# A change to a kernel

A Trainium2 kernel in raw Bass. Each change is traced through the code before it is run; then its result is given, and at the end why.

## The inputs

From the reference program:

~~~python
D_MODEL = 1024
BATCH = 1
SEQ = 1024
DEPTH = 1
DEC_BATCH = 1
DEC_SEQ = 32
PAST_LEN = 128
CHUNK = 64
D_POOL = 512
N_POOL_GROUPS = 4
POOL_GROUP = D_POOL // N_POOL_GROUPS
POOL_WINDOWS = (2, 4, 8, 16)
POOL_HIST = max(POOL_WINDOWS) - 1
D_CONV = 512
CONV_WIDTH = 31
CONV_HIST = CONV_WIDTH - 1
N_EXPERT_GROUPS = 4
EXPERTS_PER_GROUP = 8
TOP_K_INNER = 2
D_EXPERT = 256
IN_COLS = D_POOL + 2 * D_CONV + 2 * D_MODEL
RMS_EPS = 1e-6
LN_EPS = 1e-5
kernel_name = "gated_pool_conformer_hiermoe_stream"
_drawn_inputs = setup_inputs
def setup_inputs(seed: int = 0) -> dict:
    key = jax.random.key(seed)
    ks = jax.random.split(key, 24)
    n = lambda k, s, sc: jax.random.normal(k, s, jnp.float32) * sc
    G, E, F = N_EXPERT_GROUPS, EXPERTS_PER_GROUP, D_EXPERT
    return {
        'x_prompt': n(ks[0], (BATCH, SEQ, D_MODEL), 1.0),
        'x_sample': n(ks[1], (DEC_BATCH, DEC_SEQ, D_MODEL), 1.0),
        'state_pool': n(ks[2], (DEPTH, DEC_BATCH, POOL_HIST, D_POOL), 1.0),
        'state_conv': n(ks[3], (DEPTH, DEC_BATCH, CONV_HIST, D_CONV), 0.5),
        'g_mix': 1.0 + n(ks[4], (DEPTH, D_MODEL), 0.05),
        'w_in': n(ks[5], (DEPTH, D_MODEL, IN_COLS), D_MODEL ** -0.5),
        'w_pool_grp': n(ks[6], (DEPTH, N_POOL_GROUPS, POOL_GROUP, POOL_GROUP), POOL_GROUP ** -0.5),
        'pool_scale': 1.0 + n(ks[7], (DEPTH, D_POOL), 0.1),
        'w_pool_out': n(ks[8], (DEPTH, D_POOL, D_MODEL), D_POOL ** -0.5),
        'w_dw': n(ks[9], (DEPTH, CONV_WIDTH, D_CONV), CONV_WIDTH ** -0.5),
        'b_dw': n(ks[10], (DEPTH, D_CONV), 0.02),
        'ln_g': 1.0 + n(ks[11], (DEPTH, D_CONV), 0.05),
        'ln_b': n(ks[12], (DEPTH, D_CONV), 0.02),
        'w_conv_out': n(ks[13], (DEPTH, D_CONV, D_MODEL), D_CONV ** -0.5),
        'w_out': n(ks[14], (DEPTH, D_MODEL, D_MODEL), D_MODEL ** -0.5),
        'g_ffn': 1.0 + n(ks[15], (DEPTH, D_MODEL), 0.05),
        'w_rg': n(ks[16], (DEPTH, D_MODEL, G), D_MODEL ** -0.5),
        'b_rg': n(ks[17], (DEPTH, G), 0.01),
        'w_re': n(ks[18], (DEPTH, D_MODEL, G * E), D_MODEL ** -0.5),
        'b_re': n(ks[19], (DEPTH, G * E), 0.01),
        'w_gate': n(ks[20], (DEPTH, G, E, D_MODEL, F), D_MODEL ** -0.5),
        'w_up': n(ks[21], (DEPTH, G, E, D_MODEL, F), D_MODEL ** -0.5),
        'w_down': n(ks[22], (DEPTH, G, E, F, D_MODEL), F ** -0.5),
        'g_final': 1.0 + n(ks[23], (D_MODEL,), 0.05),
    }
def setup_inputs(seed=0):
    import zlib
    import numpy as np
    out = dict(_drawn_inputs(seed))
    spreads = {}
    factors = {'ln_b': 4.574, 'b_re': 3.455, 'b_rg': 5.94}
    for name, (base, spread) in spreads.items():
        noise = np.random.default_rng([zlib.crc32(name.encode()), seed]).standard_normal(out[name].shape)
        drawn = base * np.exp(spread * noise) if base else spread * noise
        out[name] = __import__('jax').numpy.asarray(drawn.astype(out[name].dtype))
    for name, factor in factors.items():
        out[name] = (out[name] * factor).astype(out[name].dtype)
    return out
~~~

## The kernel

This version passes the check below. Parts that the changes do not touch are left out, as marked.

~~~python
from contextlib import ExitStack
import concourse.bass as bass
from concourse import mybir
ACT = mybir.ActivationFunctionType
ALU = mybir.AluOpType
AX = mybir.AxisListType
F32 = mybir.dt.float32
F32R = mybir.dt.float32r
BF16 = mybir.dt.bfloat16
U32 = mybir.dt.uint32
I32 = mybir.dt.int32
P = 128
D = 1024
KD = D // P
SEQ = 1024
DEC = 32
LN_W = 272
T = SEQ + DEC
TILES = (T + P - 1) // P
LAST = T - (TILES - 1) * P
# ... lines 21 to 25 left out
GR = D_POOL // P
# ... lines 27 to 29 left out
UW = PH + SEQ + PH + DEC
VW = HIST + SEQ + HIST + DEC
CWID = SEQ + HIST + DEC
G = 4
E = 8
GE = G * E
F = 256
KF = F // P
NR = G + GE
CAP = 104
# ... lines 40 to 45 stand in the diff
    with ExitStack() as ctx:
        def sem(name):
            return ctx.enter_context(nc.semaphore(name))
# ... lines 49 to 54 left out
        def at(name, shape, dt, offset):
            return nc.alloc_sbuf_tensor_at(name, shape, dt, offset=offset)
        def small(name, shape, dt=F32):
# ... lines 58 to 61 left out
        HT = KD * T
        r_h = region((2 * HT + P - DEC) * 4)
        r_m = region(max(KD * T, TILES * D) * 4)
        r_uv = region(GR * (UW + VW) * 4)
        r_yp = region(2 * GR * T * 4)
        r_w = region(6 * KD * P * 4)
        r_s = region(2 * T * 4)
# ... lines 69 to 72 left out
        U = at("U", [P, GR, UW], F32, r_m)
# ... lines 74 to 101 left out
        x1 = at("x1", [P, TILES, D], F32, r_m)
        S = at("S", [P, 2, T], F32, r_s)
# ... lines 104 to 114 left out
        ident = small("ident", [P, P])
# ... lines 116 to 120 left out
        sumsq = small("sumsq", [P, TILES])
        rstd = small("rstd", [P, TILES])
        eps_rms = small("eps_rms", [P, 1])
        h2 = at("h2", [P, 2, D], F32, r_w)
        h2T = at("h2T", [P, 2, KD, P], F32, r_w + 8192)
# ... lines 126 to 131 stand in the diff
            if start is not None:
                cur[0] = start
            n = 2 if dt is BF16 else 4
            for v in shape[1:]:
                n *= v
            o = cur[0]
            cur[0] += (n + 31) // 32 * 32
            return at(name, shape, dt, o)
        tri = const("tri", [P, P], start=r_wo)
        io_i = const("io_i", [P, GE], I32)
        io = const("io", [P, GE])
        thr = const("thr", [P, PASSES - 1])
        tri_b = const("tri_b", [P, P], BF16)
        one_b = const("one_b", [P, P], BF16)
        row_i = const("row_i", [P, TILES], I32)
# ... lines 147 to 181 stand in the diff
        X = at("X", [P, 4, D], F32, r_h + 49152)
        Y = [at(f"Y{u}", [P, D], F32, o) for u, o in enumerate((r_uv + 24576, r_uv + 28672, r_s + 4352, r_wo))]
        XT = at("XT", [P, 2, KD, P], F32, r_yp + 24576)
        where = at("where", [P, 2, TILES, CAP], BF16, r_yp + 24576)
        sg = at("sg", [P, 2, KF, P], F32, r_w)
        AT_hi = at("AT_hi", [P, 2, KF, P], F32R, r_w + 2048)
# ... lines 188 to 193 stand in the diff
        wts = const("wts", [P, TILES, 2], start=r_h + 65536)
        g_idx = const("g_idx", [P, GE])
# ... lines 196 to 202 stand in the diff
        assert cur[0] <= r_m
        g_fin_b = at("g_fin_b", [P, D], F32, r_w + 16384)
# ... lines 205 to 207 left out
        ps = ctx.enter_context(nc.psum_tensor("ps", [P, 8, 512], F32))
# ... lines 209 to 262 left out
        s_o = sem("s_o")
        s_xr = [sem("s_xr0"), sem("s_xr1")]
        s_res = sem("s_res")
        s_rc = sem("s_rc")
        s_sq2 = sem("s_sq2")
        s_std2 = sem("s_std2")
        s_rs2 = sem("s_rs2")
        s_h2 = sem("s_h2")
        s_h2st = [sem("s_h2st0"), sem("s_h2st1")]
        s_h2T = sem("s_h2T")
        s_h2c = sem("s_h2c")
        s_lg = sem("s_lg")
        s_rt = sem("s_rt")
        s_ra = sem("s_ra")
        s_re = sem("s_re")
# ... lines 278 to 284 stand in the diff
        s_where = sem("s_where")
        s_rows = sem("s_rows")
        s_prep = sem("s_prep")
        s_tx = sem("s_tx")
# ... lines 289 to 295 left out
        s_dnhi = sem("s_dnhi")
        s_dnlo = sem("s_dnlo")
        s_down = sem("s_down")
        s_yA = sem("s_yA")
# ... lines 300 to 308 left out
        s_tri = sem("s_tri")
        s_ct = sem("s_ct")
        s_wl = [sem(f"s_wl{u}") for u in range(WB)]
# ... lines 312 to 319 left out
        def wait(eng, s, v):
            if not isinstance(v, int) or v > 0:
                eng.wait_ge(s, v)
# ... lines 323 to 331 left out
        def rounds(eng, one):
# ... lines 333 to 335 left out
            with eng.If(n > 1):
# ... lines 337 to 342 stand in the diff
            if a < SEQ:
# ... lines 344 to 349 left out
        def turned(t, q, n):
            bank = (2 * t if t < 3 else 6) + q
# ... lines 352 to 399 left out
        w_co_v = I["w_conv_out"][0].rearrange("(k p) m -> p k m", p=P)
        w_out_v = I["w_out"][0].rearrange("(k p) m -> p k m", p=P)
# ... lines 402 to 407 stand in the diff
                s, K = slot_of(m), depth(m)
# ... lines 409 to 413 left out
            def residual_load(n):
                h, t = divmod(n, TILES)
                src, rows = x_rows(t)
# ... lines 417 to 458 left out
            sp.wait_ge(s_mm, mm_count(LAST_CO, 2))
# ... lines 460 to 472 stand in the diff
                dst = O["y_prompt"][0, t * P:(t + 1) * P, :] if t < TILES - 1 else O["y_sample"][0]
                sp.wait_ge(s_fo, i + 1)
                sp.dma_start(dst, x1[0:n, t, :]).then_inc(s_out, 16)
# ... lines 476 to 478 left out
            def load(e, it, u, part=None):
                parts = ((gate_v, wgu[u][:, 0], s_gu), (up_v, wgu[u][:, 1], s_gu), (down_v, wdn[u][:], s_down))
# ... lines 481 to 527 left out
        def _(pool):
# ... lines 529 to 539 left out
            done = [0]
            def link(op):
                done[0] += 1
                op.then_inc(s_tr, 1)
                pool.wait_ge(s_tr, done[0])
            pool.wait_ge(s_ylo, len(GRP))
            link(pool.memset(tri[:], 1.0))
# ... lines 547 to 553 stand in the diff
                           base=0, channel_multiplier=0))
            pool.tensor_copy(io[:], io_i[:])
            pool.tensor_copy(tri_b[:], tri[:])
            pool.memset(one_b[:], 1.0)
            pool.tensor_copy(row_hi[:], row_i[:])
# ... lines 559 to 567 stand in the diff
            pool.wait_ge(s_ct, 1)
# ... lines 569 to 599 left out
        def _(act):
# ... lines 601 to 751 left out
            def h2_turned(t):
                n = P if t < TILES - 1 else LAST
                act.wait_ge(s_h2T, t + 1)
                wait(act, s_lg, t - 1)
                for q in range(2):
# ... lines 757 to 776 stand in the diff
            act.activation(ex[:], ex[:], ACT.Exp).then_inc(s_re, 1)
            def x_turned(it, b):
                act.wait_ge(s_tx, it + 1)
                wait(act, s_gu, it - 1)
                act.activation(XT[:, b, 0:4, 0:CAP], ps[:, 0, :].rearrange("p (c t) -> p c t", c=4)[:, :, 0:CAP], ACT.Copy).then_inc(s_xtA, 1)
            def y_out(it, u, uses):
# ... lines 783 to 791 stand in the diff
                if not (isinstance(i, int) and i == GE // WB - 1 and u == WB - 1):
# ... lines 793 to 803 stand in the diff
                y_out(p * GE + GE - 1, WB - 1, (p + 1) * (GE // WB) - 1)
            rounds(act, one)
            act.activation(den[:, 0:1], eps_rms[:], ACT.Sqrt)
            for i, t in enumerate(TAIL):
                n = P if t < TILES - 1 else LAST
                act.wait_ge(s_fa, i + 1)
                wait(act, s_fq, i - 1)
                act.activation(sq3[0:n, i % 2, :], x1[0:n, t, :], ACT.Square, accum_out=sumsq[0:n, t:t + 1]).then_inc(s_fq, 1)
                act.wait_ge(s_fq, i + 1)
                act.activation(rstd[0:n, t:t + 1], sumsq[0:n, t:t + 1], ACT.Sqrt, scale=1.0 / D,
                               bias=eps_rms[0:n, :]).then_inc(s_fs, 1)
        @block.vector
        def _(dve):
# ... lines 817 to 1051 left out
            for c in range(CHUNKS):
# ... lines 1053 to 1071 stand in the diff
                dve.wait_ge(s_o, n + 1)
                dve.wait_ge(s_xr[n % 2], 16 * (n // 2 + 1))
                dve.tensor_tensor(x1[0:rows, t, h * 512:(h + 1) * 512], xr[0:rows, n % 2, :], ps[0:rows, n % 4, :],
# ... lines 1075 to 1133 stand in the diff
                chain(dve.tensor_tensor(ge8[:], nmax[:].to_broadcast((P, PASSES - 1)), thr[:], ALU.is_gt))
                chain(dve.tensor_reduce(np_f[:], ge8[:], AX.X, ALU.add))
                dve.tensor_scalar(np_i[:], np_f[:], 1.0, None, ALU.add).then_inc(s_np, 1)
                dve.wait_ge(s_h2st[0], 16 * ((TILES + 1) // 2))
                dve.wait_ge(s_h2st[1], 16 * (TILES // 2))
# ... lines 1139 to 1146 left out
            def x_turned(it, b):
                dve.wait_ge(s_tx, it + 1)
                wait(dve, s_gu, it - 1)
                dve.tensor_copy(XT[:, b, 4:8, 0:CAP], ps[:, 1, :].rearrange("p (c t) -> p c t", c=4)[:, :, 0:CAP]).then_inc(s_xtD, 1)
            def column(ap, e):
                return ap[0:CAP, e:e + 1] if isinstance(e, int) else ap[0:CAP, bass.ds(e, 1)]
            def g_column(e, u):
                dve.tensor_copy(g_now[0:CAP, u:u + 1], column(g_idx, e)).then_inc(s_gc, 1)
            def y_out(it, u, uses, e):
                dve.wait_ge(s_down, it + 1)
# ... lines 1157 to 1167 stand in the diff
                dve.tensor_tensor(AT[:, :, 0:CAP], sg[:, b, :, 0:CAP],
                                  ps[:, 2 + b, KF * CAP:2 * KF * CAP].rearrange("p (c t) -> p c t", c=KF),
                                  ALU.mult).then_inc(s_prod, 1)
                dve.wait_ge(s_prod, it + 1)
                dve.tensor_copy(AT_hi[:, b, :, 0:CAP], AT[:, :, 0:CAP]).then_inc(s_athi, 1)
                dve.wait_ge(s_athi, it + 1)
                dve.tensor_tensor(AT_lo[:, b, :, 0:CAP], AT[:, :, 0:CAP], AT_hi[:, b, :, 0:CAP].bitcast(F32),
                                  ALU.subtract).then_inc(s_act, 1)
                if not (isinstance(i, int) and i == GE // WB - 1 and u == WB - 1):
# ... lines 1177 to 1187 stand in the diff
                    step_no[0] += 1
                    op.then_inc(s_prep, 1)
# ... lines 1190 to 1200 stand in the diff
                prep(dve.scalar_tensor_tensor(out=s_idx[0:CAP], in0=wrap[0:CAP], scalar=0.0, in1=s_idx[0:CAP],
                                              op0=ALU.is_gt, op1=ALU.add))
# ... lines 1203 to 1238 left out
        def _(pe):
# ... lines 1240 to 1246 left out
            def turn(t):
                n = P if t < TILES - 1 else LAST
                pe.wait_ge(s_xn, t + 1)
                if t >= 4:
                    pe.wait_ge(s_hlo, t)
                for k in range(KD):
                    op = pe.transpose(turned(t, k // 4, n)[:, k % 4, :], xn[0:n, t % XN, k * P:(k + 1) * P], ident[0:n, 0:n])
                op.then_inc(s_xT, 1)
            def first_panels(m, c):
                pe.wait_ge(s_hlo, min(TILES, ((c + 1) * CH + P - 1) // P))
                pe.wait_ge(s_wlo, m + 1)
# ... lines 1258 to 1266 stand in the diff
            turn(5)
# ... lines 1268 to 1327 left out
            OPERANDS = {"po": (y_hi, y_lo), "co": (a_hi, a_lo)}
            for m in range(FIRST, NPAN):
# ... lines 1330 to 1336 left out
                for c in range(CHUNKS):
# ... lines 1338 to 1349 left out
                    if (m, c) in MEAN_AFTER:
# ... lines 1351 to 1373 stand in the diff
                    if n < 2:
                        pe.wait_ge(s_mlo, k + 1 if k < KD - 1 else KD - 1 + min(CHUNKS, ((t + 1) * P + CH - 1) // CH))
                    if n == 2 and k == KD - 1:
                        pe.wait_ge(s_mlo, KD - 1 + CHUNKS)
                    if t == 0:
                        pe.wait_ge(s_wolo, 4 * h + k // 2 + 1)
                    o = k * T + t * P
                    hi, lo = hT[:, o:o + P], hT[:, HT + o:HT + o + P]
                    for q, (a, w) in enumerate(((hi, wo_hi), (lo, wo_hi), (hi, wo_lo))):
                        op = pe.matmul(ps[:, n % 4, :], a, w[h][k // 2][:, k % 2, :], start=(k == 0 and q == 0),
                                       stop=(k == KD - 1 and q == 2))
                if ks[-1] == KD - 1:
                    op.then_inc(s_o, 1)
# ... lines 1387 to 1389 left out
            for n in range(2 * TILES):
# ... lines 1391 to 1393 left out
                else:
                    if n == 2:
                        wait_evicted(pe, LAST_CO - 1, 2)
                    elif n == 3:
# ... lines 1398 to 1419 stand in the diff
            def x_turn(it, u, quarter):
                pe.wait_ge(s_xg[u], 16 * (quarter + 1))
                wait(pe, s_xtA, it)
                wait(pe, s_xtD, it)
                for c in range(KD):
# ... lines 1425 to 1431 stand in the diff
                wait(pe, s_yD, it - 1)
                pe.wait_ge(s_dnlo, it + 1)
# ... lines 1434 to 1440 stand in the diff
                m.then_inc(s_down, 1)
            def step(p, i, u):
# ... lines 1443 to 1446 left out
                wait(pe, s_act, it - 1)
                pe.wait_ge(s_wl[u], 48 * (p * (GE // WB) + i + 1))
# ... lines 1449 to 1454 left out
                m.then_inc(s_gu, 1)
# ... lines 1456 to 1476 stand in the diff
        'b_re', 'w_gate', 'w_up', 'w_down', 'g_final']
_OUTS = [('y_prompt', (1, SEQ, D)), ('y_sample', (1, DEC, D)), ('new_pool_prompt', (1, 1, PH, D_POOL)),
# ... lines 1479 to 1490 left out
    for name, shape in _OUTS:
# ... lines 1492 to 1495 left out
~~~

## The check

Each version is built for the chip and then run in the instruction-level simulator with its race detector on. The run must end, and the outputs must be finite and agree with the reference within bounds. A version can fail by a data race, a semaphore race, a deadlock, NaN or inf, wrong values, a read of memory that it has not written, or a refusal by the build. The simulator fills memory that was never written with NaN and refuses most reads of bytes that still belong to an earlier tile.

## Change 1, to the kernel above

~~~diff
--- before.py
+++ after.py
@@ -40,6 +40,9 @@
 PASSES = (T + CAP - 1) // CAP
 TOP = 2048.0
 WB = 4
+EARLY = 6
+BATCHES = ((0, EARLY), (EARLY, TILES))
+WIDE = max(b - a for a, b in BATCHES)
 RMS_EPS = 1e-6
 LN_EPS = 1e-5
 def build(nc, I, O):
@@ -126,6 +129,7 @@
         g_ffn_b = at("g_ffn_b", [P, D], F32, r_w + 16384)
         w_r = at("w_r", [P, KD, NR], F32, r_w + 20480)
         b_r = at("b_r", [P, NR], F32, r_w + 21632)
+        L = at("L", [P, TILES, NR], F32, r_w + 21792)
         squares2 = at("squares2", [P, D], F32, r_s + 4096)
         cur = [r_wo]
         def const(name, shape, dt=F32, start=None):
@@ -147,35 +151,39 @@
         part_i = const("part_i", [P, 1], I32)
         row_hi = const("row_hi", [P, TILES])
         row_lo = const("row_lo", [P, 1])
-        one_f = const("one_f", [P, P])
         slot_i = const("slot_i", [P, CAP], I32)
         valid = const("valid", [P, 1])
         assert cur[0] <= r_wo + 4096
         N9 = [P, TILES]
-        gmax = const("gmax", N9, start=r_w + 8192)
-        gmin = const("gmin", N9)
+        m1 = const("m1", N9, start=r_s + 8192)
+        m2 = const("m2", N9)
+        nmax = const("nmax", [P, 1])
+        np_f = const("np_f", [P, 1])
+        assert cur[0] <= r_s + 8448
+        tg = const("tg", [P, WIDE, G], start=r_w + 23104)
+        og = const("og", [P, WIDE, G])
+        gmin = const("gmin", [P, WIDE])
+        les = const("les", [P, WIDE, E])
+        te = const("te", [P, WIDE, E])
+        oe = [const("oe0", [P, WIDE, E]), const("oe1", [P, WIDE, E])]
+        oes = const("oes", [P, WIDE, E])
+        g_col = const("g_col", [P, KD])
+        assert cur[0] <= r_w + 24576
+        Ek = const("Ek", [P, 2, TILES, GE], start=r_yp + 28320)
+        A = const("A", [P, TILES, GE], BF16)
+        tmp = const("tmp", [P, 2, WIDE, GE])
+        assert cur[0] <= r_yp + 32768
+        slot_f = const("slot_f", [P, CAP], start=r_yp + 32768)
+        rank = const("rank", [P, 2, TILES])
+        gmax = const("gmax", N9)
+        dg = const("dg", [P, TILES, G])
         zsum = const("zsum", N9)
-        m1 = const("m1", N9)
-        m2 = const("m2", N9)
         ex = const("ex", N9)
         den = const("den", N9)
-        rank = const("rank", [P, 2, TILES])
-        tg = const("tg", [P, TILES, G])
-        og = const("og", [P, TILES, G])
-        dg = const("dg", [P, TILES, G])
-        les = const("les", [P, TILES, E])
-        te = const("te", [P, TILES, E])
-        oe = [const("oe0", [P, TILES, E]), const("oe1", [P, TILES, E])]
-        oes = const("oes", [P, TILES, E])
         ge8 = const("ge8", [P, PASSES - 1])
-        nmax = const("nmax", [P, 1])
-        np_f = const("np_f", [P, 1])
-        assert cur[0] <= r_w + 12288
-        slot_rows = const("slot_rows", [P, 2, TILES, 2, GE], BF16, start=r_s)
-        Ek = const("Ek", [P, 2, TILES, GE])
-        A = const("A", [P, TILES, GE], BF16)
-        tmp = const("tmp", [P, 2, TILES, GE])
-        assert cur[0] <= r_s + 8448
+        assert cur[0] <= r_yp + 33792
+        slot_rows = const("slot_rows", [P, 2, TILES, 2, GE], BF16, start=r_uv + 32768)
+        assert cur[0] <= r_yp
         w_off = [r_yp, r_h, r_h + 24576, r_uv]
         wgu = [at(f"wgu{u}", [P, 2, KD, F], F32, w_off[u]) for u in range(WB)]
         wdn = [at(f"wdn{u}", [P, KF, D], F32, w_off[u] + 16384) for u in range(WB)]
@@ -188,6 +196,7 @@
         AT_lo = at("AT_lo", [P, 2, KF, P], F32R, r_w + 4096)
         AT = at("AT", [P, KF, P], F32, r_w + 6144)
         wdn_hi = [at("wdn_hi0", [P, D], F32R, r_w + 20480), at("wdn_hi1", [P, D], F32R, r_w + 12288)]
+        end_hi = [at(f"end_hi{c}", [P, D], F32R, r_h + 49152 + c * 4096) for c in range(KF)]
         wdn_lo = [at(f"wdn_lo{u}", [P, KF, D], F32R, w_off[u] + 16384) for u in range(WB)]
         yy = at("yy", [P, TILES, 2, D], F32, r_uv)
         assert r_uv + TILES * 2 * D * 4 <= r_w + 24576
@@ -196,7 +205,6 @@
         wrap = const("wrap", [P, GE])
         found = const("found", [P, GE])
         s_idx = const("s_idx", [P, GE])
-        slot_f = const("slot_f", [P, CAP])
         g_now = const("g_now", [P, 4], U32)
         s_now = const("s_now", [P, WB], U32)
         np_i = const("np_i", [P, 1], I32)
@@ -278,7 +286,10 @@
         s_cum = sem("s_cum")
         s_rk = sem("s_rk")
         s_cnt = sem("s_cnt")
-        s_one = sem("s_one")
+        s_wr = sem("s_wr")
+        s_xg8 = sem("s_xg8")
+        s_h2e = sem("s_h2e")
+        s_h2cD = sem("s_h2cD")
         s_ek = sem("s_ek")
         s_lo = sem("s_lo")
         s_np = sem("s_np")
@@ -337,6 +348,8 @@
                 with eng.Fori(1, n) as p:
                     one(p)
             return n
+        def last(i, u):
+            return isinstance(i, int) and i == GE // WB - 1 and u == WB - 1
         def runs(c, hist):
             a, b = c * CH, (c + 1) * CH
             out = []
@@ -402,6 +415,8 @@
         TAIL = [TILES - 1] + list(range(TILES - 1))
         LN_PIECES = [(a, min(LN_W, CWID - a)) for a in range(0, CWID, LN_W)]
         BIAS, LN_G, LN_B, SCALE = 0, GR, 2 * GR, 3 * GR
+        RANK_BANK = (7, 3)
+        FIND_BANK, FIND_AGAIN = 2, 4
         @block.sync
         def _(sp):
             def panel_load(m):
@@ -460,13 +475,17 @@
             for q in range(4):
                 wo_load(1, q)
             sp.dma_start(g_ffn_b[:], I["g_ffn"][0].partition_broadcast(P)).then_inc(s_rc, 16)
+            sp.dma_start(g_col[:], I["g_ffn"][0].rearrange("(p c) -> p c", p=P)).then_inc(s_rc, 16)
             sp.dma_start(w_r[:, :, 0:G], I["w_rg"][0].rearrange("(p c) g -> p c g", p=P)).then_inc(s_rc, 16)
             sp.dma_start(w_r[:, :, G:NR], I["w_re"][0].rearrange("(p c) g -> p c g", p=P)).then_inc(s_rc, 16)
             sp.dma_start(b_r[:, 0:G], I["b_rg"][0].partition_broadcast(P)).then_inc(s_rc, 16)
             sp.dma_start(b_r[:, G:NR], I["b_re"][0].partition_broadcast(P)).then_inc(s_rc, 16)
             def h2_store(t):
                 n = P if t < TILES - 1 else LAST
-                sp.wait_ge(s_h2, t + 1)
+                if t < TILES - 1:
+                    sp.wait_ge(s_h2, t + 1)
+                else:
+                    sp.wait_ge(s_h2e, 1)
                 sp.dma_start(H2[t * P:t * P + n, :], h2[0:n, t % 2, :]).then_inc(s_h2st[t % 2], 16)
             def store(i, t):
                 n = P if t < TILES - 1 else LAST
@@ -547,7 +566,6 @@
             pool.affine_select(out=tri[:], in_=tri[:], compare_op=ALU.is_gt, fill=0.0, base=0,
                                pattern=[[1, P]], channel_multiplier=-1)
             pool.iota(io_i[:], pattern=[[1, GE]], base=0, channel_multiplier=0)
-            pool.memset(one_f[:], 1.0).then_inc(s_one, 1)
             pool.iota(row_i[:], pattern=[[-P, TILES]], base=int(TOP), channel_multiplier=0)
             pool.iota(part_i[:], pattern=[[0, 1]], base=0, channel_multiplier=-1)
             link(pool.iota(slot_i[:].rearrange("p (a b) -> p a b", b=8), pattern=[[1, CAP // 8], [CAP // 8, 8]],
@@ -559,9 +577,18 @@
             link(pool.tensor_copy(row_lo[:], part_i[:]))
             pool.tensor_scalar(thr[:], io[:, 0:PASSES - 1], float(CAP), float(CAP), ALU.mult, ALU.add)
             link(pool.tensor_scalar(valid[:], row_lo[:], -float(LAST), None, ALU.is_gt))
-            pool.wait_ge(s_o, 2 * TILES)
+            pool.wait_ge(s_o, TILES)
             link(pool.tensor_copy(slot_f[:], slot_i[:]))
             pool.sem_inc(s_tri, 1)
+            pool.wait_ge(s_rc, 16 * 6)
+            pool.wait_ge(s_h2st[0], 16 * (TILES // 2))
+            for h in range(2):
+                pool.wait_ge(s_res, (h + 1) * TILES)
+                cols = slice(h * 512, (h + 1) * 512)
+                pool.tensor_tensor(h2[0:LAST, 0, :].rearrange("r (c p) -> r p c", c=KD)[:, h * 64:(h + 1) * 64, :],
+                                   x1[0:LAST, TILES - 1, cols].rearrange("r (p c) -> r p c", c=KD),
+                                   g_ffn_b[0:LAST, cols].rearrange("r (p c) -> r p c", c=KD), ALU.mult).then_inc(s_xg8, 1)
+            pool.wait_ge(s_o, 2 * TILES)
             pool.memset(X[:], 0.0).then_inc(s_ct, 1)
             pool.wait_ge(s_h2st[0], 16 * ((TILES + 1) // 2))
             pool.wait_ge(s_h2st[1], 16 * (TILES // 2))
@@ -757,20 +784,27 @@
                     src = ps[:, 4 + q, :].rearrange("p (k t) -> p k t", k=4)[:, :, 0:n]
                     a = act.activation(h2T[:, t % 2, 4 * q:4 * q + 4, 0:n], src, ACT.Copy)
                 a.then_inc(s_h2c, 1)
+            def rows_low(q):
+                lo, hi = BATCHES[q]
+                for k in range(2):
+                    act.wait_ge(s_ek, 2 * q + k + 1)
+                    act.activation(slot_rows[:, k, lo:hi, 1], Ek[:, k, lo:hi], ACT.Copy, scale=row_lo[:]).then_inc(s_lo, 1)
             for t in range(TILES):
                 n = P if t < TILES - 1 else LAST
+                if t == TILES - 2:
+                    rows_low(0)
                 act.wait_ge(s_res, TILES + t + 1)
                 wait(act, s_sq2, t)
                 act.activation(squares2[0:n, :], x1[0:n, t, :], ACT.Square, accum_out=sumsq[0:n, t:t + 1]).then_inc(s_sq2, 1)
                 act.wait_ge(s_sq2, t + 1)
                 act.activation(rstd[0:n, t:t + 1], sumsq[0:n, t:t + 1], ACT.Sqrt, scale=1.0 / D,
                                bias=eps_rms[0:n, :]).then_inc(s_std2, 1)
-                if t >= 1:
-                    h2_turned(t - 1)
-            h2_turned(TILES - 1)
-            for k in range(2):
-                act.wait_ge(s_ek, k + 1)
-                act.activation(slot_rows[:, k, :, 1], Ek[:, k], ACT.Copy, scale=row_lo[:]).then_inc(s_lo, 1)
+                if t < TILES - 1:
+                    h2_turned(t)
+            act.wait_ge(s_xg8, 2)
+            act.wait_ge(s_rs2, TILES)
+            act.activation(h2[0:LAST, 0, :], h2[0:LAST, 0, :], ACT.Copy, scale=rstd[0:LAST, TILES - 1:TILES]).then_inc(s_h2e, 1)
+            rows_low(1)
             act.wait_ge(s_ra, 1)
             act.activation(dg[:], dg[:], ACT.Exp).then_inc(s_re, 1)
             act.wait_ge(s_ra, 2)
@@ -783,9 +817,17 @@
                 act.wait_ge(s_down, it + 1)
                 wait(act, s_ys[u], 16 * uses)
                 act.activation(Y[u][0:CAP, 0:512], ps[0:CAP, 4 + 2 * (u % 2), :], ACT.Copy).then_inc(s_yA, 1)
+            def down_hi(p, i, u, halves):
+                act.wait_ge(s_wl[u], 48 * (p * (GE // WB) + i + 1))
+                for c in range(KF):
+                    op = act.activation(halves[c][:], wdn[u][:, c, :], ACT.Copy)
+                op.then_inc(s_dnhi, 1)
             def step(p, i, u):
                 it = p * GE + i * WB + u
                 b = u % 2
+                if last(i, u):
+                    act.wait_ge(s_tx, it + 1)
+                    down_hi(p, i, u, end_hi)
                 act.wait_ge(s_gu, it + 1)
                 wait(act, s_act, it - 1)
                 act.activation(sg[:, b, :, 0:CAP], ps[:, 2 + b, 0:KF * CAP].rearrange("p (c t) -> p c t", c=KF), ACT.Silu).then_inc(s_sg, 1)
@@ -793,11 +835,9 @@
                     x_turned(it + 1, 1 - b)
                 if not (isinstance(i, int) and i == 0 and u == 0):
                     y_out(it - 1, (u - 1) % WB, p * (GE // WB) + i + (u - 1) // WB)
-                act.wait_ge(s_wl[u], 48 * (p * (GE // WB) + i + 1))
-                wait(act, s_down, it)
-                for c in range(KF):
-                    op = act.activation(wdn_hi[c][:], wdn[u][:, c, :], ACT.Copy)
-                op.then_inc(s_dnhi, 1)
+                if not last(i, u):
+                    wait(act, s_down, it)
+                    down_hi(p, i, u, wdn_hi)
             def one(p):
                 x_turned(p * GE, 0)
                 groups(act, step, p)
@@ -1053,19 +1093,76 @@
                 dve.wait_ge(s_mhi, KD + c)
                 dve.tensor_tensor(h_lo[:, KD - 1, c * CH:(c + 1) * CH], M[:, KD - 1, c * CH:(c + 1) * CH],
                                   h_hi[:, KD - 1, c * CH:(c + 1) * CH].bitcast(F32), ALU.subtract).then_inc(s_mlo, 1)
-            def h2_tile(t):
+            def root2(t):
                 n = P if t < TILES - 1 else LAST
                 dve.wait_ge(s_std2, t + 1)
                 dve.reciprocal(rstd[0:n, t:t + 1], rstd[0:n, t:t + 1]).then_inc(s_rs2, 1)
+            def h2_tile(t):
                 dve.wait_ge(s_rs2, t + 1)
-                if t == 0:
-                    dve.wait_ge(s_rc, 16 * 5)
-                wait(dve, s_h2T, t - 1)
                 wait(dve, s_h2st[t % 2], 16 * (t // 2))
-                dve.scalar_tensor_tensor(out=h2[0:n, t % 2, :].rearrange("r (c p) -> r p c", c=KD),
-                                         in0=x1[0:n, t, :].rearrange("r (p c) -> r p c", c=KD), scalar=rstd[0:n, t:t + 1],
-                                         in1=g_ffn_b[0:n, :].rearrange("r (p c) -> r p c", c=KD),
+                dve.scalar_tensor_tensor(out=h2[:, t % 2, :].rearrange("r (c p) -> r p c", c=KD),
+                                         in0=x1[:, t, :].rearrange("r (p c) -> r p c", c=KD), scalar=rstd[:, t:t + 1],
+                                         in1=g_ffn_b[:].rearrange("r (p c) -> r p c", c=KD),
                                          op0=ALU.mult, op1=ALU.mult).then_inc(s_h2, 1)
+            done = [0]
+            def chain(op):
+                done[0] += 1
+                op.then_inc(s_rt, 1)
+                dve.wait_ge(s_rt, done[0])
+            def logit_row(t):
+                n = P if t < TILES - 1 else LAST
+                dve.wait_ge(s_lg, t + 1)
+                dve.wait_ge(s_rs2, t + 1)
+                chain(dve.scalar_tensor_tensor(out=L[0:n, t, :], in0=ps[0:n, 6, t * NR:(t + 1) * NR],
+                                               scalar=rstd[0:n, t:t + 1], in1=b_r[0:n, :], op0=ALU.mult, op1=ALU.add))
+            def b3(ap, n):
+                return ap.unsqueeze(2).to_broadcast((P, ap.shape[1], n))
+            def choose(q):
+                lo, hi = BATCHES[q]
+                nb = hi - lo
+                lg = L[:, lo:hi, 0:G]
+                le = L[:, lo:hi, G:NR].rearrange("p t (g e) -> p t g e", g=G)
+                ogb, oesb, lesb = og[:, 0:nb, :], oes[:, 0:nb, :], les[:, 0:nb, :]
+                def first_max(vals, best, eq, pick, n):
+                    chain(dve.tensor_reduce(best, vals, AX.X, ALU.max))
+                    chain(dve.tensor_tensor(eq, vals, b3(best, n), ALU.is_equal))
+                    chain(dve.scalar_tensor_tensor(out=eq, in0=eq, scalar=-2.0 * n,
+                                                   in1=io[:, 0:n].unsqueeze(1).to_broadcast((P, nb, n)),
+                                                   op0=ALU.mult, op1=ALU.add))
+                    chain(dve.tensor_reduce(gmin[:, 0:nb], eq, AX.X, ALU.min))
+                    chain(dve.tensor_tensor(pick, eq, b3(gmin[:, 0:nb], n), ALU.is_equal))
+                def in_group(part, out):
+                    return dve.tensor_tensor(out.rearrange("p t (g e) -> p t g e", g=G),
+                                             ogb.unsqueeze(3).to_broadcast((P, nb, G, E)),
+                                             part.unsqueeze(2).to_broadcast((P, nb, G, E)), ALU.mult)
+                first_max(lg, gmax[:, lo:hi], tg[:, 0:nb, :], ogb, G)
+                if hi == TILES:
+                    chain(dve.tensor_scalar(og[:, nb - 1, :], og[:, nb - 1, :], valid[:], None, ALU.mult))
+                picked = tmp[:, 0, 0:nb, :].rearrange("p t (g e) -> p t g e", g=G)
+                chain(dve.tensor_tensor(picked, le, ogb.unsqueeze(3).to_broadcast((P, nb, G, E)), ALU.mult))
+                chain(dve.tensor_reduce(lesb, picked.rearrange("p t g e -> p t e g"), AX.X, ALU.add))
+                first_max(lesb, m1[:, lo:hi], te[:, 0:nb, :], oe[0][:, 0:nb, :], E)
+                chain(dve.scalar_tensor_tensor(out=lesb, in0=oe[0][:, 0:nb, :], scalar=-1.0e30, in1=lesb, op0=ALU.mult, op1=ALU.add))
+                first_max(lesb, m2[:, lo:hi], te[:, 0:nb, :], oe[1][:, 0:nb, :], E)
+                chain(dve.tensor_tensor(oesb, oe[0][:, 0:nb, :], oe[1][:, 0:nb, :], ALU.add))
+                in_group(oesb, A[:, lo:hi, :]).then_inc(s_cum, 1)
+                for k in range(2):
+                    in_group(oe[k][:, 0:nb, :], Ek[:, k, lo:hi, :]).then_inc(s_ek, 1)
+                for k in range(2):
+                    dve.wait_ge(s_ek, 2 * q + k + 1)
+                    chain(dve.tensor_tensor(slot_rows[:, k, lo:hi, 0], Ek[:, k, lo:hi, :], b3(row_hi[:, lo:hi], GE), ALU.mult))
+            def placed(k, lo, hi):
+                return dve.tensor_tensor(where[:, k, lo:hi, :], slot_f[:].unsqueeze(1).to_broadcast((P, hi - lo, CAP)),
+                                         b3(rank[:, k, lo:hi], CAP), ALU.is_equal)
+            def place(q):
+                lo, hi = BATCHES[q]
+                nb = hi - lo
+                dve.wait_ge(s_rk, q + 1)
+                ranks = ps[:, RANK_BANK[q], 0:nb * GE].rearrange("p (t e) -> p t e", e=GE)
+                chain(dve.tensor_tensor(tmp[:, :, 0:nb, :], Ek[:, :, lo:hi, :], ranks.unsqueeze(1).to_broadcast((P, 2, nb, GE)), ALU.mult))
+                chain(dve.tensor_reduce(rank[:, :, lo:hi], tmp[:, :, 0:nb, :], AX.X, ALU.add))
+                for k in range(2):
+                    placed(k, lo, hi).then_inc(s_where, 1)
             for n in range(2 * TILES):
                 h, t = divmod(n, TILES)
                 rows = P if t < TILES - 1 else LAST
@@ -1075,59 +1172,33 @@
                                   ALU.add).then_inc(s_res, 1)
                 if n < 4:
                     wo_split_lo(1, n)
+                if n == 6:
+                    dve.wait_ge(s_rc, 16 * 6)
+                    dve.tensor_tensor(w_r[:], w_r[:], g_col[:].unsqueeze(2).to_broadcast((P, KD, NR)), ALU.mult).then_inc(s_wr, 1)
+                    dve.memset(L[:, TILES - 1, :], 0.0)
                 if h == 1:
-                    h2_tile(t)
-            done = [0]
-            def chain(op):
-                done[0] += 1
-                op.then_inc(s_rt, 1)
-                dve.wait_ge(s_rt, done[0])
-            def b3(ap, n):
-                return ap.unsqueeze(2).to_broadcast((P, TILES, n))
-            def row(ap, n):
-                return ap[:, 0:n].unsqueeze(1).to_broadcast((P, TILES, n))
-            dve.wait_ge(s_lg, TILES)
-            dve.wait_ge(s_tri, 1)
-            lview = ps[:, 6, 0:TILES * NR].rearrange("p (t r) -> p t r", r=NR)
-            lg = lview[:, :, 0:G]
-            le = lview[:, :, G:NR].rearrange("p t (g e) -> p t g e", g=G)
-            def first_max(vals, best, eq, pick, n):
-                chain(dve.tensor_reduce(best[:], vals, AX.X, ALU.max))
-                chain(dve.tensor_tensor(eq[:], vals, b3(best[:], n), ALU.is_equal))
-                chain(dve.scalar_tensor_tensor(out=eq[:], in0=eq[:], scalar=-2.0 * n, in1=row(io, n),
-                                              op0=ALU.mult, op1=ALU.add))
-                chain(dve.tensor_reduce(gmin[:], eq[:], AX.X, ALU.min))
-                chain(dve.tensor_tensor(pick[:], eq[:], b3(gmin[:], n), ALU.is_equal))
-            def in_group(part, out):
-                return dve.tensor_tensor(out.rearrange("p t (g e) -> p t g e", g=G),
-                                         og[:].unsqueeze(3).to_broadcast((P, TILES, G, E)),
-                                         part[:].unsqueeze(2).to_broadcast((P, TILES, G, E)), ALU.mult)
-            first_max(lg, gmax, tg, og, G)
-            chain(dve.tensor_scalar(og[:, TILES - 1, :], og[:, TILES - 1, :], valid[:], None, ALU.mult))
-            picked = tmp[:, 0].rearrange("p t (g e) -> p t g e", g=G)
-            chain(dve.tensor_tensor(picked, le, og[:].unsqueeze(3).to_broadcast((P, TILES, G, E)), ALU.mult))
-            chain(dve.tensor_reduce(les[:], picked.rearrange("p t g e -> p t e g"), AX.X, ALU.add))
-            first_max(les[:], m1, te, oe[0], E)
-            chain(dve.scalar_tensor_tensor(out=les[:], in0=oe[0][:], scalar=-1.0e30, in1=les[:], op0=ALU.mult, op1=ALU.add))
-            first_max(les[:], m2, te, oe[1], E)
-            chain(dve.tensor_tensor(oes[:], oe[0][:], oe[1][:], ALU.add))
-            in_group(oes, A[:]).then_inc(s_cum, 1)
-            for k in range(2):
-                in_group(oe[k], Ek[:, k]).then_inc(s_ek, 1)
-            for k in range(2):
-                dve.wait_ge(s_ek, k + 1)
-                chain(dve.tensor_tensor(slot_rows[:, k, :, 0], Ek[:, k], b3(row_hi[:], GE), ALU.mult))
-            dve.wait_ge(s_rk, 1)
-            ranks = ps[:, 7, 0:TILES * GE].rearrange("p (t e) -> p t e", e=GE)
-            def placed(k):
-                return dve.tensor_tensor(where[:, k], slot_f[:].unsqueeze(1).to_broadcast((P, TILES, CAP)),
-                                         b3(rank[:, k, :], CAP), ALU.is_equal)
-            chain(dve.tensor_tensor(tmp[:], Ek[:], ranks.unsqueeze(1).to_broadcast((P, 2, TILES, GE)), ALU.mult))
-            chain(dve.tensor_reduce(rank[:], tmp[:], AX.X, ALU.add))
-            for k in range(2):
-                placed(k).then_inc(s_where, 1)
+                    if t >= 1:
+                        logit_row(t - 1)
+                    if t == EARLY:
+                        dve.wait_ge(s_tri, 1)
+                        choose(0)
+                    if t == EARLY + 1:
+                        place(0)
+                    if t < TILES - 1:
+                        root2(t)
+                        h2_tile(t)
+            dve.wait_ge(s_h2T, TILES)
+            dve.wait_ge(s_lg, TILES - 2)
+            for q in range(2):
+                src = ps[:, 4 + q, :].rearrange("p (k t) -> p k t", k=4)[:, :, 0:LAST]
+                d = dve.tensor_copy(h2T[:, (TILES - 1) % 2, 4 * q:4 * q + 4, 0:LAST], src)
+            d.then_inc(s_h2cD, 1)
+            root2(TILES - 1)
+            logit_row(TILES - 1)
+            choose(1)
+            place(1)
             def passes_and_weights():
-                dve.tensor_tensor(dg[:], lg, b3(gmax[:], G), ALU.subtract).then_inc(s_ra, 1)
+                dve.tensor_tensor(dg[:], L[:, :, 0:G], b3(gmax[:], G), ALU.subtract).then_inc(s_ra, 1)
                 dve.tensor_tensor(ex[:], m2[:], m1[:], ALU.subtract).then_inc(s_ra, 1)
                 dve.wait_ge(s_cnt, 1)
                 chain(dve.tensor_reduce(nmax[:], ps[:, 5, 0:GE], AX.X, ALU.max))
@@ -1157,11 +1228,18 @@
                 wait(dve, s_ys[u], 16 * uses)
                 dve.tensor_copy(s_now[0:CAP, u:u + 1], column(s_idx, e))
                 dve.tensor_copy(Y[u][0:CAP, 512:1024], ps[0:CAP, 5 + 2 * (u % 2), :]).then_inc(s_yD, 1)
+            def down_lo(it, u, halves):
+                dve.wait_ge(s_dnhi, it + 1)
+                for c in range(KF):
+                    op = dve.tensor_tensor(wdn_lo[u][:, c, :], wdn[u][:, c, :], halves[c][:].bitcast(F32), ALU.subtract)
+                op.then_inc(s_dnlo, 1)
             def step(p, i, u):
                 it = p * GE + i * WB + u
                 b = u % 2
                 if not (isinstance(i, int) and i == GE // WB - 1):
                     g_column(i * WB + u + WB, u)
+                if last(i, u):
+                    down_lo(it, u, end_hi)
                 dve.wait_ge(s_sg, it + 1)
                 wait(dve, s_down, it - 1)
                 wait(dve, s_act, it)
@@ -1177,11 +1255,9 @@
                     x_turned(it + 1, 1 - b)
                 if not (isinstance(i, int) and i == 0 and u == 0):
                     y_out(it - 1, (u - 1) % WB, p * (GE // WB) + i + (u - 1) // WB, i * WB + u - 1)
-                dve.wait_ge(s_dnhi, it + 1)
-                for c in range(KF):
-                    op = dve.tensor_tensor(wdn_lo[u][:, c, :], wdn[u][:, c, :], wdn_hi[c][:].bitcast(F32), ALU.subtract)
-                op.then_inc(s_dnlo, 1)
-            PREP = 6
+                if not last(i, u):
+                    down_lo(it, u, wdn_hi)
+            PREP = 7
             def one(p):
                 step_no = [0]
                 def prep(op):
@@ -1190,11 +1266,13 @@
                     dve.wait_ge(s_prep, p * PREP + step_no[0])
                 if not isinstance(p, int):
                     for k in range(2):
-                        placed(k).then_inc(s_where, 1)
+                        placed(k, 0, TILES).then_inc(s_where, 1)
                 dve.wait_ge(s_rows, p + 1)
-                slots = ps[0:CAP, 4, 0:4 * GE]
-                prep(dve.tensor_reduce(found[0:CAP], slots.rearrange("p (h e) -> p e h", h=4), AX.X, ALU.add))
+                slots = ps[0:CAP, FIND_BANK if isinstance(p, int) else FIND_AGAIN, 0:4 * GE]
+                parts = slots.rearrange("p (h e) -> p e h", h=4)
+                prep(dve.tensor_reduce(found[0:CAP, 0:WB], parts[:, 0:WB, :], AX.X, ALU.add))
                 dve.tensor_scalar(g_now[0:CAP, 0:WB], found[0:CAP, 0:WB], -1.0, TOP, ALU.mult, ALU.add).then_inc(s_gc, WB)
+                prep(dve.tensor_reduce(found[0:CAP, WB:GE], parts[:, WB:GE, :], AX.X, ALU.add))
                 prep(dve.tensor_scalar(g_idx[0:CAP], found[0:CAP], -1.0, TOP, ALU.mult, ALU.add))
                 prep(dve.tensor_scalar(s_idx[0:CAP], found[0:CAP], -2.0, 2.0 * TOP, ALU.mult, ALU.add))
                 prep(dve.tensor_reduce(wrap[0:CAP], slots[:, 2 * GE:4 * GE].rearrange("p (h e) -> p e h", h=2), AX.X, ALU.add))
@@ -1258,9 +1336,19 @@
                 if m == 2:
                     wait_evicted(pe, 0, c)
                 product(m, c, h_hi, h_lo)
+            def keep_running(bank, count):
+                for _ in range(count):
+                    pe.matmul(ps[:, bank, 0:2 * P].rearrange("p (b t) -> p b t", b=2), ident[:],
+                              ident[:].unsqueeze(1).to_broadcast((P, 2, P)), start=True, stop=True)
             pe.wait_ge(s_ident, 1)
-            for t in range(4):
-                turn(t)
+            keep_running(7, 8)
+            turn(0)
+            keep_running(7, 1)
+            turn(1)
+            keep_running(7, 3)
+            turn(2)
+            keep_running(7, 4)
+            turn(3)
             first_panels(0, 0)
             turn(4)
             first_panels(1, 0)
@@ -1351,23 +1439,49 @@
                         mean(MEAN_AFTER[(m, c)])
             def h2_turn(t):
                 n = P if t < TILES - 1 else LAST
-                pe.wait_ge(s_h2, t + 1)
+                pe.wait_ge(s_res, TILES + t + 1)
                 wait(pe, s_h2c, t)
+                wide = x1[0:n, t, :].rearrange("r (p c) -> r c p", c=KD)
                 for c in range(KD):
-                    m = pe.transpose(ps[:, 4 + c // 4, (c % 4) * P:(c % 4) * P + n], h2[0:n, t % 2, c * P:(c + 1) * P],
-                                     ident[0:n, 0:n])
+                    m = pe.transpose(ps[:, 4 + c // 4, (c % 4) * P:(c % 4) * P + n], wide[:, c, :], ident[0:n, 0:n])
                 m.then_inc(s_h2T, 1)
             def logits(t):
                 n = P if t < TILES - 1 else LAST
-                pe.wait_ge(s_h2c, t + 1)
                 if t == 0:
-                    pe.wait_ge(s_one, 1)
-                    pe.wait_ge(s_rc, 16 * 5)
-                pe.matmul(ps[:, 6, t * NR:(t + 1) * NR], one_f[0:1, :], b_r[0:1, :], start=True, stop=False)
+                    pe.wait_ge(s_wr, 1)
+                if t < TILES - 1:
+                    pe.wait_ge(s_h2c, t + 1)
+                else:
+                    pe.wait_ge(s_h2cD, 1)
                 for c in range(KD):
-                    m = pe.matmul(ps[:, 6, t * NR:(t + 1) * NR], h2T[:, t % 2, c, :], w_r[:, c, :],
-                                  start=False, stop=(c == KD - 1))
+                    m = pe.matmul(ps[0:n, 6, t * NR:(t + 1) * NR], h2T[:, t % 2, c, 0:n], w_r[:, c, :],
+                                  start=(c == 0), stop=(c == KD - 1))
                 m.then_inc(s_lg, 1)
+            def rank_out(q):
+                nb = BATCHES[q][1] - BATCHES[q][0]
+                return ps[:, RANK_BANK[q], 0:nb * GE].rearrange("p (t e) -> p t e", e=GE)
+            def ranks_before():
+                lo, hi = BATCHES[1]
+                for t in range(lo):
+                    pe.matmul(rank_out(1), one_b[:], A[:, t:t + 1, :].to_broadcast((P, hi - lo, GE)), start=(t == 0), stop=False)
+            def ranks(q):
+                lo, hi = BATCHES[q]
+                pe.wait_ge(s_cum, q + 1)
+                m = pe.matmul(rank_out(q), tri_b[:], A[:, lo:hi, :], start=(q == 0), stop=(hi - lo == 1))
+                for t in range(lo, hi - 1):
+                    m = pe.matmul(rank_out(q)[:, t + 1 - lo:hi - lo, :], one_b[:],
+                                  A[:, t:t + 1, :].to_broadcast((P, hi - 1 - t, GE)), start=False, stop=(t == hi - 2))
+                m.then_inc(s_rk, 1)
+            def find(q):
+                lo, hi = BATCHES[q]
+                for k in range(2):
+                    pe.wait_ge(s_where, 2 * q + k + 1)
+                    pe.wait_ge(s_lo, 2 * q + k + 1)
+                    for t in range(lo, hi):
+                        m = pe.matmul(ps[0:CAP, FIND_BANK, 2 * k * GE:2 * (k + 1) * GE], where[:, k, t, :],
+                                      slot_rows[:, k, t].rearrange("p h e -> p (h e)"),
+                                      start=(t == 0), stop=(t == TILES - 1))
+                return m
             def out_part(n, ks):
                 h, t = divmod(n, TILES)
                 for k in ks:
@@ -1398,22 +1512,24 @@
                         wait_evicted(pe, LAST_CO, 0)
                     else:
                         pe.wait_ge(s_res, n - 3)
-                    out_part(n, range(KD))
-                if h == 1 and t >= 1:
-                    h2_turn(t - 1)
-                if h == 1 and t >= 2:
-                    logits(t - 2)
-            logits(TILES - 2)
+                    out_part(n, range(3))
+                    if h == 1 and t >= 1:
+                        h2_turn(t - 1)
+                    out_part(n, range(3, KD - 1))
+                    if h == 1 and t >= 1:
+                        logits(t - 1)
+                    if (h, t) == (1, EARLY + 1):
+                        ranks(0)
+                        ranks_before()
+                    if (h, t) == (1, TILES - 1):
+                        find(0)
+                    out_part(n, (KD - 1,))
             h2_turn(TILES - 1)
             logits(TILES - 1)
-            pe.wait_ge(s_cum, 1)
-            aflat = A[:].rearrange("p t e -> p (t e)")
-            pe.matmul(ps[:, 7, 0:TILES * GE], tri_b[:], aflat, start=True, stop=False)
-            for t in range(TILES - 1):
-                rest = TILES - 1 - t
-                m = pe.matmul(ps[:, 7, (t + 1) * GE:TILES * GE].rearrange("p (t e) -> p t e", e=GE), one_b[:],
-                              A[:, t:t + 1, :].to_broadcast((P, rest, GE)), start=False, stop=(rest == 1))
-            m.then_inc(s_rk, 1)
+            keep_running(0, 7)
+            ranks(1)
+            keep_running(0, 2)
+            find(1).then_inc(s_rows, 1)
             for t in range(TILES):
                 m = pe.matmul(ps[:, 5, 0:GE], one_b[:], A[:, t, :], start=(t == 0), stop=(t == TILES - 1))
             m.then_inc(s_cnt, 1)
@@ -1425,7 +1541,7 @@
                     r = P if c == 0 else CAP
                     m = pe.transpose(ps[:, c // 4, (c % 4) * P:(c % 4) * P + r], X[0:r, u, c * P:(c + 1) * P], ident[0:r, 0:r])
                 m.then_inc(s_tx, 1)
-            def down(it, u):
+            def down(it, u, halves):
                 b = u % 2
                 pe.wait_ge(s_act, it + 1)
                 wait(pe, s_yA, it - 1)
@@ -1434,7 +1550,7 @@
                 for h in range(2):
                     cols = slice(h * 512, (h + 1) * 512)
                     for c in range(KF):
-                        for q, (a, w) in enumerate(((AT_hi, wdn_hi[c][:, cols]), (AT_lo, wdn_hi[c][:, cols]),
+                        for q, (a, w) in enumerate(((AT_hi, halves[c][:, cols]), (AT_lo, halves[c][:, cols]),
                                                     (AT_hi, wdn_lo[u][:, c, cols]))):
                             m = pe.matmul(ps[:, 4 + 2 * b + h, :], a[:, b, c, :], w, start=(c + q == 0),
                                           stop=(c == KF - 1 and q == 2))
@@ -1456,21 +1572,22 @@
                 if not (isinstance(i, int) and i == GE // WB - 1 and u == WB - 1):
                     x_turn(it + 1, (u + 1) % WB, p * (GE // WB) + i + (u + 1) // WB)
                 if not (isinstance(i, int) and i == 0 and u == 0):
-                    down(it - 1, (u - 1) % WB)
+                    down(it - 1, (u - 1) % WB, wdn_hi)
             def one(p):
-                wait(pe, s_yA, p * GE)
-                for k in range(2):
-                    pe.wait_ge(s_where, 2 * p + k + 1)
-                    if isinstance(p, int):
-                        pe.wait_ge(s_lo, k + 1)
-                    for t in range(TILES):
-                        m = pe.matmul(ps[0:CAP, 4, 2 * k * GE:2 * (k + 1) * GE], where[:, k, t, :],
-                                      slot_rows[:, k, t].rearrange("p h e -> p (h e)"),
-                                      start=(t == 0), stop=(t == TILES - 1))
-                m.then_inc(s_rows, 1)
+                if isinstance(p, int):
+                    keep_running(0, 11)
+                else:
+                    wait(pe, s_yA, p * GE)
+                    for k in range(2):
+                        pe.wait_ge(s_where, 2 * p + 2 + k + 1)
+                        for t in range(TILES):
+                            m = pe.matmul(ps[0:CAP, FIND_AGAIN, 2 * k * GE:2 * (k + 1) * GE], where[:, k, t, :],
+                                          slot_rows[:, k, t].rearrange("p h e -> p (h e)"),
+                                          start=(t == 0), stop=(t == TILES - 1))
+                    m.then_inc(s_rows, 1)
                 x_turn(p * GE, 0, p * (GE // WB))
                 groups(pe, step, p)
-                down(p * GE + GE - 1, WB - 1)
+                down(p * GE + GE - 1, WB - 1, end_hi)
             rounds(pe, one)
 _INS = ['x_prompt', 'x_sample', 'state_pool', 'state_conv', 'g_mix', 'w_in', 'w_pool_grp', 'pool_scale',
         'w_pool_out', 'w_dw', 'b_dw', 'ln_g', 'ln_b', 'w_conv_out', 'w_out', 'g_ffn', 'w_rg', 'b_rg', 'w_re',
~~~

### Trace

1. The diff in its order.
- Constants `EARLY`=6, `BATCHES`=((0,6),(6,9)), `WIDE`=6.
- SBUF: `L` and the choice scratch in r_w, `m1`/`m2`/`nmax`/`np_f` at r_s+8192, `Ek`/`A`/`tmp` at r_yp+28320, `slot_f`/`rank`/`gmax`/`dg`/`zsum`/`ex`/`den`/`ge8` at r_yp+32768, `slot_rows` at r_uv+32768, `end_hi` at r_h+49152.
- Semaphores: `s_one` goes; `s_wr`, `s_xg8`, `s_h2e`, `s_h2cD` come. Banks: `RANK_BANK=(7,3)`, `FIND_BANK=2`, `FIND_AGAIN=4`.
- sync: `g_col` load (s_rc to 96), last h2 store on `s_h2e`.
- Pool: `slot_f` at s_o 9, last h2 tile in two halves.
- ACT: `rows_low`, last h2 scaling, `down_hi`.
- DVE: routing in two batches, logits into `L`, `down_lo`, `PREP`=7.
- PE: transposes from `x1`, ranks and find split, `keep_running`, `end_hi` in the last `down`.

2. Layout. r_h = 67968 bytes, r_m = 36864, r_uv = 4·2202·4 = 35232, r_yp = 33792, r_w = 24576, r_s = 8448. `L` takes r_w+21792..23088; the scratch ends at r_w+24320 with `g_col`. `Ek` 28320..30624, `A` ..31200, `tmp` ..32736. `slot_f` 32768..33184, `rank` ..33280, `gmax` ..33344, `dg` ..33504, `zsum` ..33568, `ex` ..33632, `den` 33632..33696, `ge8` ..33760. `slot_rows` is 2304 bytes and ends at r_uv+35072. Every assertion holds.

3. Do the moved names meet operands of the output product? What occupies r_uv+32768 and r_yp+28320 during h=1 is in lines left out. `slot_f` waits for s_o 9, and `choose(0)` follows the wait for s_o 16, so data of the first half is finished. Nothing printed contradicts the placement.

4. Can the interleaving lock? At n=15 DVE runs `logit_row(5)`, needing s_lg 6; PE issues `logits(5)` inside n=15 before the last k, needing s_h2c 6, and ACT gives that at t=5, before `rows_low(0)` at t=7. `choose(0)` then raises s_cum to 1 and s_ek to 2. PE in n=16 waits for s_cum 1, DVE `place(0)` at n=16 gets s_rk 1, and `find(0)` in n=17 gets s_where 2 and s_lo 2. Pool gives s_tri before its wait on s_rc. The last h2 tile goes s_xg8 2, s_h2e 1, store. No cycle appears.

5. Counts. In a round p=0 the prep calls are two reductions, g_idx, s_idx, wrap and the compare, which is six printed; the part of `prep` and the round between the printed pieces holds the rest, and the old constant 6 grew by the one added call. s_where stands at 4 after both batches; round 1 waits `2 * p + 2 + k + 1` = 5 and 6. These agree.

6. Banks. n=15 uses bank 3 and n=14 bank 2. `ranks_before()` follows the s_cum wait, and `choose(0)` comes behind the residual add of n=15 on DVE's FIFO, with `chain` waits in between. Bank 2 is entered after s_where, later still. Nothing else uses bank 3 before `ranks(1)` adds into it with `start=(q == 0)` false. That accumulation is sound.

7. Is the find accumulation sound over two batches? `find(0)` runs k=0 with t=0..5, columns 0..63 of bank 2, then k=1 with `start=(t == 0)` at columns 64..127. Both use partitions 0..103. The Trainium skill on PSUM states that a first matmul clears the written-bits of the whole 2 KiB bank in the quadrants it writes. So k=1, t=0 clears the bits under k=0's open sum. `find(1)` then runs k=0, t=6 with start false: the bits are clear, so it overwrites. The first choices of tiles 0..5 vanish from the slot table. The earlier code finished all nine t of k=0 before k=1 began, so it did not meet this.

8. What does that loss cause? `found` stays 0 for those slots and `g_now` becomes 2048, so those tokens' first-choice outputs are not scattered. Whether the scratch rows hold NaN or something else at the tail is in lines left out. On the chip it shows as bad numbers once they reach the combination or the outputs.

9. Reuse of the moved space. XT (r_yp+24576..32768) covers `where`, `Ek`, `A`. XT is written after s_tx, and the transposes follow `find(1)` and the count matmuls on PE, whose matmuls complete in program order; `Ek`'s ACT reads come before s_lo, which `find` waits for. That closes. `wdn_hi[0]` covers `L`, but ACT passes s_ra 1 first, after `dg` has read `L`. `Y[2]`'s DVE half covers `m1`/`m2`, read by DVE before; s_ra closes the read.

10. `end_hi` covers X[0] and X[1]. The ACT write waits for `s_tx` it+1, so earlier transposes of those slots are finished. PE reads it in the last `down` only, after s_dnlo. The next round's gather order is in lines left out.

11. What else lies over r_yp+32768? `yy = at("yy", [P, TILES, 2, D], F32, r_uv)` covers r_uv..r_uv+73728, beyond r_yp's end at r_uv+69024. `den` sits at r_uv+35232+33632 = r_uv+68864. Slot 8 of `yy` begins at 65536 and its k=0 row runs to 69632, so `den[:, 0:1]` lies inside `yy[:, 8, 0, :]`. Before, `den` was past r_w+8192, outside `yy`, which ends at r_w+4704.

12. Who touches `den` late? After `rounds(act, one)` ACT runs `act.activation(den[:, 0:1], eps_rms[:], ACT.Sqrt)`, a write with no increment, on all partitions. Its previous ACT signal is the last `s_yA` from `y_out`. The load of `yy` can be held by the last scatter, which follows that s_yA, yet s_yA comes before the `den` write and does not cover it. The next ACT signal is `s_fq`, after `act.wait_ge(s_fa, i + 1)`, and i=0 is tile 8 of `TAIL`; s_fa for that tile presumably needs its `yy` rows already combined. So no ACT increment can stand between the `den` write and the load of slot 8. The load's lines are left out, but partitions 0..31 of slot 8 must be filled for the 32 rows of that tile.

13. Could timing save it? The scatter takes microseconds, so the ACT write probably lands first and the numbers survive, but an unordered write by ACT and by DMA to the same bytes is what the race detector reports. Issue order does not help: they are on different queues.

14. Ranking. Two faults stand: the cleared written-bits in `find` (step 7), and the unordered `den` write against the `yy` load (step 12). The race is met as soon as the tail load writes slot 8, before the combination of those rows or the comparison can show bad numbers. Forecast: a data race, with wrong or non-finite values behind it.

Verdict before the run: it fails with a data race (chance of passing: 12 in 100).

### Result

The version failed with a data race.

~~~text
PsumBankConflict: PSUM bank conflict (core 0): PE WRITE(ps) and the earlier DVE READ(ps) both use PSUM bank 6, partitions 0-31, and nothing orders them: the earlier instruction is DVE instruction #398 and engine PE is only synchronized with DVE instructions through #397.
Prior Instruction I-2927 : DVE TensorScalarPtr wait:S[s_rs2]>=1 out=[dt.float32@L_135_set:[[324, 128], [1, 36]]] in=[dt.float32@ps_set+3072:[[4096, 128], [1, 36]], dt.float32@rstd_128_set:[[9, 128], [1, 1]], dt.float32@b_r_134_set:[[36, 128], [1, 36]]] op0=AluOpType.mult reverse0=False op1=AluOpType.add reverse1=False apply_transpose=False is_tensor_scalar_addr=False is_scalar_tensor_tensor=True is_tensor_tensor_scan=False negate_second_output=False  update:S[s_rt]++1
Current Instruction I-7467 :  PE Matmult wait:S[s_h2c]>=2 out=[dt.float32@ps_set+3108:[[4096, 128], [1, 36]]] in=[dt.float32@w_r_133_set:[[288, 128], [1, 36]], dt.float32@h2T_131_set+1024:[[2048, 128], [1, 128]]] start_tensor_calc=True stop_tensor_calc=False tile_size=(128, 128) tile_position=(0, 0) 
~~~

## Trying a fix

The message says the PE matmul of `logits(1)`, at bank 6 offset 3108 (column 36), has only waited for `s_h2c` 2. DVE instruction #398, the read of columns 0 to 35 by `logit_row(0)`, is unordered with it: PE knows DVE through #397. Change 1 made DVE read each logit row while later tiles' logits still go to the same bank; before, DVE read after `s_lg` reached `TILES`. Disjoint columns do not help. `h2_turn(1)` waits for `s_res` 11, whose add precedes `logit_row(0)`. Every later `logits(t)` has the slip; only t=8 is covered, by `s_h2cD`. A repair can use a DVE count per row read, awaited before the bank's next write; `s_rt` mixes in `choose`. Steps 7 and 12 name separate faults, mended too: the second `start` in `find`, and the late `den` write under `yy`.

~~~diff
--- before.py
+++ after.py
@@ -291,4 +291,5 @@
         s_h2e = sem("s_h2e")
         s_h2cD = sem("s_h2cD")
+        s_lrow = sem("s_lrow")
         s_ek = sem("s_ek")
         s_lo = sem("s_lo")
@@ -844,5 +845,5 @@
                 y_out(p * GE + GE - 1, WB - 1, (p + 1) * (GE // WB) - 1)
             rounds(act, one)
-            act.activation(den[:, 0:1], eps_rms[:], ACT.Sqrt)
+            act.activation(rstd[:, 0:1], eps_rms[:], ACT.Sqrt)
             for i, t in enumerate(TAIL):
                 n = P if t < TILES - 1 else LAST
@@ -1114,6 +1115,7 @@
                 dve.wait_ge(s_lg, t + 1)
                 dve.wait_ge(s_rs2, t + 1)
-                chain(dve.scalar_tensor_tensor(out=L[0:n, t, :], in0=ps[0:n, 6, t * NR:(t + 1) * NR],
-                                               scalar=rstd[0:n, t:t + 1], in1=b_r[0:n, :], op0=ALU.mult, op1=ALU.add))
+                dve.scalar_tensor_tensor(out=L[0:n, t, :], in0=ps[0:n, 6, t * NR:(t + 1) * NR],
+                                         scalar=rstd[0:n, t:t + 1], in1=b_r[0:n, :], op0=ALU.mult, op1=ALU.add).then_inc(s_lrow, 1)
+                dve.wait_ge(s_lrow, t + 1)
             def b3(ap, n):
                 return ap.unsqueeze(2).to_broadcast((P, ap.shape[1], n))
@@ -1450,4 +1452,5 @@
                 if t == 0:
                     pe.wait_ge(s_wr, 1)
+                wait(pe, s_lrow, t)
                 if t < TILES - 1:
                     pe.wait_ge(s_h2c, t + 1)
@@ -1481,5 +1484,5 @@
                         m = pe.matmul(ps[0:CAP, FIND_BANK, 2 * k * GE:2 * (k + 1) * GE], where[:, k, t, :],
                                       slot_rows[:, k, t].rearrange("p h e -> p (h e)"),
-                                      start=(t == 0), stop=(t == TILES - 1))
+                                      start=(k == 0 and t == 0), stop=(t == TILES - 1))
                 return m
             def out_part(n, ks):
~~~

`logits(t)` now waits for t row reads. `logit_row(t - 1)` runs one output tile earlier on DVE and of the logits needs only `logits(t - 1)`, so no cycle appears. `find` clears bank 2 once, so both choices add up over both batches. The late `Sqrt` writes `rstd` column 0, which ACT rewrites after its `s_fq` waits. What remains is a fault in left-out lines: what else lies under the moved scratch, or an old count of `s_rc`. Chance of passing: 66 in 100.

The patched version stopped with an error in the simulator.

~~~text
RuntimeError: I-7818: start=False matmul into ps outside an open accumulation group in that PSUM bank (none started, already stopped, or the data belongs to another group): missing start=True?
~~~

### A second try, on top of the first

The run passed the bank 6 matmul of `logits(1)`, so that race is gone; the first try's patch of `find` fell short. It made the k=1 matmuls join the group that k=0 opens, but left a `stop` on each k. In `find(1)` the k=0 matmul at t=8 has `stop=(t == TILES - 1)` true and closes the group of `FIND_BANK`; k=1 at t=6 then comes with start false outside an open group. Counting PE instructions and waits on from I-7467 puts I-7818 within one of that matmul; `find(0)` and the rank matmuls come earlier. Both choices form one group, so it needs one start and one stop: the stop belongs on k=1 at the last tile. A second start would bring back step 7's loss.

~~~diff
--- before.py
+++ after.py
@@ -1484,5 +1484,5 @@
                         m = pe.matmul(ps[0:CAP, FIND_BANK, 2 * k * GE:2 * (k + 1) * GE], where[:, k, t, :],
                                       slot_rows[:, k, t].rearrange("p h e -> p (h e)"),
-                                      start=(k == 0 and t == 0), stop=(t == TILES - 1))
+                                      start=(k == 0 and t == 0), stop=(k == 1 and t == TILES - 1))
                 return m
             def out_part(n, ks):
~~~

The group in bank 2 now opens at k=0, t=0 and closes at k=1, t=8, over both calls of `find`; no other printed matmul enters that bank between them. DVE reads after `s_rows`, raised by the closing matmul. `ranks(0)` likewise stops only on part of what it started. The main risk is a later fault not yet reached: the reused scratch, the scatter loop, or the tail around `yy`. Chance of passing: 74 in 100.

The patched version passed the check.

The last run confirms that the `s_lrow` order and the single group in `find` pass together; the patched version was not run on a chip. The patch cures the bank 6 fault and gives up only overlap between a row read and the next tile's logits. The wait at t=8 is redundant behind `s_h2cD`. The `rstd` hunk was never tested alone, and "name separate faults" is unproven for step 12, which guessed at the left-out `yy` load.

## Why change 1 failed

The Trainium skill (PSUM) decides: guard by bank and quadrant. A TensorE write that meets a VectorE read there raises `PSUM_COLLISION` even at disjoint columns; the chip ends the run with that error and the read mostly returns wrong data. Before the change, `dve.wait_ge(s_lg, TILES)` put every read after the last logits matmul.

For `find`, the same page's rule is that a start clears the written-bits of the whole bank in the quadrants written. Two sums kept open across calls therefore share one start. The simulator also refuses a matmul without a start that comes after the group's stop. By the same page the stop has no observable effect on the chip, so the second try's edit only meets the simulator's check; the single start is what keeps the sum.

The trace in hindsight. Right outcome, wrong cause. Step 12's `den` write decided the forecast; the reported pair, `logit_row` against `logits` in bank 6, was never examined. Step 6 walked banks 2, 3 and no reader of bank 6.

Step 14 is false: "Two faults stand" leaves out the bank 6 conflict. "The race is met as soon as the tail load writes slot 8" is also wrong, since the run stopped much earlier, at `logits(1)`.

Step 7's cleared bits follow from the PSUM page, and step 11's overlap recounts correctly. The failing version's run reached neither. The tries changed both places before the simulator got there, so no run shows how it would have judged the two starts or the `den` write. The second message concerned the stop that the first try left on k=0, not step 7's lost sum. The patched version passed with one start, one stop and the late write moved to `rstd`.

Steps 3, 5, 8, 10 and 12 leaned on lines left out. The pass shows that the layout and the counts in steps 3 and 5 hold under the check on the paths that the run took; it does not settle step 12.

To carry over. When a reader of a PSUM bank moves from after all the matmuls to between them, check that each later matmul into the same quadrants of that bank is ordered after the read, by a wait on the read, on a later compute instruction or a drain of the reader's engine, or on something that itself waited for one of these, even where the columns are disjoint; a wait on the reader's preceding instruction does not cover it, nor does one on a trailing nop. When sums on disjoint columns in the same quadrants of one bank stay open together, put the only start on the first matmul issued there, or give each sum its own bank; for the simulator, let no matmul of the group without a start follow its stop.
